# A change to a kernel

A Trainium2 kernel in Tile. Each change is traced through the code before it is run; then its result is given, and at the end why.

## The inputs

From the reference program:

~~~python
D_MODEL = 1024
BATCH = 1
SEQ = 256
DEPTH = 2
GRID_W = 64
CTX_LEN = 256
WIN_H = 8
WIN_W = 16
HD_A = 64
H_A = D_MODEL // 2 // HD_A
H_B = 4
DV_B = D_MODEL // 2 // H_B
DK_B = DV_B // 2
MLSTM_CHUNK = 64
HD_C = 128
H_C = D_MODEL // HD_C
KV_C = max(H_C // 4, 1)
Q_BLOCK = 128
ROPE_THETA = 10000.0
N_EXPERTS = 16
N_GROUPS = 4
EXP_PER_GROUP = N_EXPERTS // N_GROUPS
TOP_K = 2
D_FF_EXPERT = D_MODEL // 2
N_EVEN = (DEPTH + 1) // 2
N_ODD = DEPTH // 2
D_MIX = H_A * HD_A + H_B * DV_B
SIZES_EVEN = (H_A * HD_A, H_A * HD_A, H_A * HD_A,
              H_B * DK_B, H_B * DK_B, H_B * DV_B, H_B * DV_B, 4 * H_B)
D_IN_EVEN = sum(SIZES_EVEN)
SIZES_ODD = (H_C * HD_C, KV_C * HD_C, KV_C * HD_C)
D_IN_ODD = sum(SIZES_ODD)
EPS = 1e-6
NEG_BIG = -1e30
kernel_name = "hybrid_natten_mlstm_gqa_moe_prefix"
_drawn_inputs = setup_inputs
def setup_inputs(seed: int = 0) -> dict:
    key = jax.random.key(seed)
    ks = jax.random.split(key, 32)
    D = D_MODEL
    def nrm(k, shape, scale):
        return jax.random.normal(k, shape, jnp.float32) * scale
    i_b = nrm(ks[13], (N_EVEN, 2, H_B), 0.1)
    f_b = 3.0 + 3.0 * jax.random.uniform(ks[14], (N_EVEN, 2, H_B), jnp.float32)
    mlstm_gate_b = jnp.stack([i_b[:, 0], f_b[:, 0], i_b[:, 1], f_b[:, 1]], axis=1).reshape(N_EVEN, 4 * H_B)
    return {
        "x": nrm(ks[0], (BATCH, SEQ, D), 1.0),
        "c": nrm(ks[1], (BATCH, D), 1.0),
        "ctx": nrm(ks[2], (BATCH, CTX_LEN, D), 1.0),
        "c_ctx": nrm(ks[3], (D,), 1.0),
        "ada_w": nrm(ks[4], (DEPTH, D, 6 * D), 0.5 * D ** -0.5),
        "ada_b": nrm(ks[5], (DEPTH, 6 * D), 0.02),
        "norm_mix_g": 1.0 + nrm(ks[6], (DEPTH, D), 0.05),
        "norm_ffn_g": 1.0 + nrm(ks[7], (DEPTH, D), 0.05),
        "even_w_in": nrm(ks[8], (N_EVEN, D, D_IN_EVEN), D ** -0.5),
        "even_w_out": nrm(ks[9], (N_EVEN, D_MIX, D), D_MIX ** -0.5),
        "na_q_norm_g": 1.0 + nrm(ks[10], (N_EVEN, HD_A), 0.05),
        "na_k_norm_g": 1.0 + nrm(ks[11], (N_EVEN, HD_A), 0.05),
        "na_rpb": nrm(ks[12], (N_EVEN, H_A, 2 * WIN_H - 1, 2 * WIN_W - 1), 0.02),
        "mlstm_gate_b": mlstm_gate_b,
        "mlstm_norm_g": 1.0 + nrm(ks[15], (N_EVEN, H_B * DV_B), 0.05),
        "odd_w_in": nrm(ks[16], (N_ODD, D, D_IN_ODD), D ** -0.5),
        "odd_w_out": nrm(ks[17], (N_ODD, H_C * HD_C, D), (H_C * HD_C) ** -0.5),
        "gqa_q_norm_g": 1.0 + nrm(ks[18], (N_ODD, HD_C), 0.05),
        "gqa_k_norm_g": 1.0 + nrm(ks[19], (N_ODD, HD_C), 0.05),
        "router_w": nrm(ks[20], (D, N_EXPERTS), D ** -0.5),
        "router_b": nrm(ks[21], (N_EXPERTS,), 0.01),
        "exp_w1": nrm(ks[22], (DEPTH, N_EXPERTS, D, D_FF_EXPERT), D ** -0.5),
        "exp_w3": nrm(ks[23], (DEPTH, N_EXPERTS, D, D_FF_EXPERT), D ** -0.5),
        "exp_w2": nrm(ks[24], (DEPTH, N_EXPERTS, D_FF_EXPERT, D), D_FF_EXPERT ** -0.5),
    }
def setup_inputs(seed=0):
    import zlib
    import numpy as np
    out = dict(_drawn_inputs(seed))
    spreads = {}
    factors = {'na_q_norm_g': 8.0,
     'na_k_norm_g': 8.0,
     'na_rpb': 31.159,
     'mlstm_norm_g': 3.077,
     'gqa_q_norm_g': 8.0,
     'gqa_k_norm_g': 8.0}
    for name, (base, spread) in spreads.items():
        noise = np.random.default_rng([zlib.crc32(name.encode()), seed]).standard_normal(out[name].shape)
        drawn = base * np.exp(spread * noise) if base else spread * noise
        out[name] = __import__('jax').numpy.asarray(drawn.astype(out[name].dtype))
    for name, factor in factors.items():
        out[name] = (out[name] * factor).astype(out[name].dtype)
    return out
~~~

## The kernel

This version passes the check below. Parts that the changes do not touch are left out, as marked.

~~~python
import math
from contextlib import ExitStack
import concourse.bass as bass
import concourse.tile as tile
from concourse import mybir
F32 = mybir.dt.float32
F32R = mybir.dt.float32r
I32 = mybir.dt.int32
AF = mybir.ActivationFunctionType
OP = mybir.AluOpType
AX = mybir.AxisListType
PSUM = bass.MemoryType.PSUM
DRAM = bass.MemoryType.DRAM
P = 128
D = 1024
J = D // P
L = 256
S = 256
T = L + S
# ... lines 20 to 22 left out
H_C, HD_C, KV_C = 8, 128, 2
NE = 16
F = 512
EPS = 1e-6
NEG = -1e30
CAP, HALF = 128, 64
# ... lines 29 to 75 left out
def _model(tc, nc, ctx, A, out, dbg):
    V, SC, PE, GP, SY = nc.vector, nc.scalar, nc.tensor, nc.gpsimd, nc.sync
# ... lines 78 to 84 left out
    def wt_(shape, tag, dt=F32):
        pool = cur["late"] if tag in cur.get("lt", ()) else cur["wk"]
        return pool.tile(shape, dt, tag=tag, name=tag, bufs=cur["wb"].get(tag, 1))
# ... lines 88 to 103 left out
    def wtile(src, a, c, pool=None, t=None):
# ... lines 105 to 127 left out
    slots = const.tile([P, P], F32, name="slots")
    GP.iota(slots, pattern=[[1, P]], base=0, channel_multiplier=0, allow_small_or_imprecise_dtypes=True)
# ... lines 130 to 132 left out
    V.tensor_scalar(ident, jp, 0.0, None, op0=OP.is_equal)
# ... lines 134 to 139 left out
    V.tensor_scalar(home, pidx, float(T), None, op0=OP.add)
# ... lines 141 to 144 left out
    V.tensor_scalar(tri, jp, 0.0, None, op0=OP.is_gt)
    maskf = const.tile([P, P], F32, name="maskf")
    V.tensor_scalar(maskf, jp, 0.0, NEG, op0=OP.is_lt, op1=OP.mult)
    maskb = const.tile([P, P], F32, name="maskb")
    V.tensor_scalar(maskb, jp, 0.0, NEG, op0=OP.is_gt, op1=OP.mult)
# ... lines 150 to 157 left out
        V.tensor_scalar(x, src, mul, EPS, op0=OP.mult, op1=OP.add)
# ... lines 159 to 178 left out
    def square_sum(quads, j, tag, held=None):
# ... lines 180 to 195 left out
        n, nb = T, NB
# ... lines 197 to 205 left out
    def ada_tiles(l, g, pool=None):
        src = A["ada_w"][l].rearrange("(j p) c -> p j c", p=P)
        for k in range(J):
            yield wtile(src[:, k:k + 1, g * 2048:(g + 1) * 2048], 1, 2048, pool)
    def ada_group(l, g, tag="ad", tiles=None):
# ... lines 211 to 217 left out
        for v in range(2):
            src = pt.rearrange("p jj (v h r) -> p v h jj r", v=2, h=2)[:, v, :, :, 0:2]
            dst = mod[l][:, 2 * g + v].rearrange("p (h jj) m -> p h jj m", h=2)
# ... lines 221 to 227 left out
    def splitw(w, eng=V):
        a, b = w.shape[1:] if len(w.shape) == 3 else (1, w.shape[1])
        both = []
# ... lines 231 to 233 left out
        hi, lo = both
        SC.copy(hi, w)
        eng.tensor_tensor(lo, w, hi.bitcast(F32), op=OP.subtract)
# ... lines 237 to 262 left out
    def moe_front(l, lat0, A2, pool):
        n0 = lat0 * L
        n, nm = T - n0, 2 - lat0
        nb = n // P
# ... lines 267 to 270 left out
        def step(j):
# ... lines 272 to 291 left out
        def finish(rt, put_row, brow, lgb, counts=None):
# ... lines 293 to 297 left out
            rs = rt.tile([P, nb], F32, name="rs")
            rsqrt(rs, tp[:, :, 0], 1.0 / D, [P, nb])
# ... lines 300 to 306 left out
            R = lambda name, k=NE: rt.tile([P, nb, k], F32, name=name)
            g4 = [P, nb, 4, 4]
            v4 = lambda t: t.rearrange("p b (g e) -> p b g e", g=4)
            score, sel, t0, t1 = R("score"), R("sel"), R("t0"), R("t1")
            for b in range(nb):
                V.scalar_tensor_tensor(t1[:, b, :], tp[:, b, 32:32 + NE], rs[:, b:b + 1], lgb[:, b * P // L, :],
# ... lines 313 to 317 left out
            V.tensor_tensor(sel, score, rb[:, None, :].to_broadcast([P, nb, NE]), op=OP.add)
            rank, gs, grank = R("rank"), R("gs", 4), R("grank", 4)
            msk, pos, wts = R("msk"), R("pos"), R("wts")
            def ranks(dst, src, x, name):
                d = rt.tile([P, x, 4, 4], F32, name="d" + name)
                s4 = [P, x, 4, 4]
                V.tensor_tensor(d, src[:, :, None, :].to_broadcast(s4), src[:, :, :, None].to_broadcast(s4), op=OP.subtract)
                V.tensor_tensor(d, d, below[:, None].to_broadcast(s4), op=OP.is_gt)
                V.tensor_reduce(dst, d, axis=AX.X, op=OP.add)
            m4 = lambda t: t.rearrange("p b (g e) -> p (b g) e", g=4)
            ranks(m4(rank), m4(sel), 4 * nb, "e")
            V.scalar_tensor_tensor(t0, rank, 2.0, sel, op0=OP.is_lt, op1=OP.mult)
            V.tensor_reduce(gs, v4(t0), axis=AX.X, op=OP.add)
# ... lines 331 to 333 left out
            V.scalar_tensor_tensor(v4(msk), v4(rank), 2.0, grank[:, :, :, None].to_broadcast(g4), op0=OP.is_lt, op1=OP.mult)
            mx = R("mx", 1)
            pp = pt_([P, nb, NE], "t")
            for c in range(nb - 1):
                PE.matmul(pp[:, c + 1:, :], lhsT=ones, rhs=msk[:, c:c + 1, :].to_broadcast([P, nb - 1 - c, NE]),
# ... lines 339 to 343 left out
            V.tensor_tensor(t1, score, msk, op=OP.mult)
            V.tensor_reduce(mx, t1, axis=AX.X, op=OP.add)
            V.reciprocal(mx, mx)
            V.tensor_tensor(pos, pp, t0, op=OP.add)
            V.tensor_tensor(wts, t1, mx.to_broadcast([P, nb, NE]), op=OP.mult)
            rows_half(1)
            return pos, wts, msk
        return step, finish
    FIX = 2
    DYN = NE - FIX
    NX = 16
    def ranked(cn, both, lanes, ctl):
        sq_ = [P, DYN, DYN]
        ahead, perm = (both[:, i * DYN * DYN:(i + 1) * DYN * DYN].rearrange("p (r e) -> p r e", r=DYN) for i in range(2))
        key, rank, byrank = (both[:, (2 * DYN + i) * DYN:][:, 0:DYN] for i in range(3))
        V.scalar_tensor_tensor(key, cn[:, FIX:], float(NE), slots[:, 0:DYN], op0=OP.mult, op1=OP.subtract)
        V.tensor_tensor(ahead, key[:, None, :].to_broadcast(sq_), key[:, :, None].to_broadcast(sq_), op=OP.is_gt)
        V.tensor_reduce(rank, ahead, axis=AX.X, op=OP.add)
        V.tensor_tensor(perm, rank[:, None, :].to_broadcast(sq_), slots[:, 0:DYN, None].to_broadcast(sq_), op=OP.is_equal)
        V.tensor_tensor(ahead, perm, slots[:, None, FIX:NE].to_broadcast(sq_), op=OP.mult)
        V.tensor_reduce(byrank, ahead, axis=AX.X, op=OP.add)
# ... lines 365 to 379 stand in the diff
        V.tensor_reduce(lst[:, 0, :], le, axis=AX.X, op=OP.add)
        V.tensor_tensor(le, le, ext[:, None, :].to_broadcast(sq_), op=OP.mult)
        V.tensor_reduce(lst[:, 1, :], le, axis=AX.X, op=OP.add)
        V.tensor_tensor(lst[:, 2, :], slots[:, 0:NX], lst[:, 1, :], op=OP.subtract)
        V.tensor_tensor(le, slots[:, None, 0:NE].to_broadcast(sq_), lst[:, 0, :, None].to_broadcast(sq_), op=OP.is_equal)
        V.tensor_tensor(le, le, cap[:, None, :].to_broadcast(sq_), op=OP.mult)
# ... lines 386 to 393 stand in the diff
                A["exp_w2"][l].rearrange("e (p j) d -> e p j d", p=P))
    below = const.tile([P, 4, 4], F32, name="below")
    V.tensor_tensor(below, slots[:, None, 0:4].to_broadcast([P, 4, 4]), slots[:, 0:4, None].to_broadcast([P, 4, 4]), op=OP.is_lt)
    V.tensor_scalar(below, below, -1.2e-38, None, op0=OP.mult)
    BIG = 6
    BLOCKS = [(0,), (1,), (8, 9), (2,), (3,), (10, 11), (4,), (5,), (12, 13), (6,), (7,), (14, 15)]
    class Stream:
        def __init__(self):
            self.w, self.ctl, self.reg, self.loaded = experts(0), None, {}, {}
            up = lambda i: [(l, x, q) for x in range(2) for q in range(2) for l in BLOCKS[i]]
            down = lambda i: [(l, 2, q) for q in range(2) for l in BLOCKS[i]]
            self.todo = [k for i in range(FIX) for k in up(i)] + [k for i in range(FIX) for k in down(i)]
            for i in range(FIX, len(BLOCKS) + 1):
                self.todo += (up(i) if i < len(BLOCKS) else []) + (down(i - 1) if i > FIX else [])
        def load(self):
            l, x, q = self.todo.pop(0)
            w = self.w[x]
            if l < FIX:
                src = w[l]
            else:
                if l not in self.reg:
                    c = NX + 1 + l
                    self.reg[l] = nc.values_load(self.ctl[0:1, c:c + 1], engines=[mybir.EngineType.SP], min_val=0, max_val=NE - 1)
                src = w[bass.ds(self.reg[l], 1)].rearrange("o p j f -> p (o j) f")
            m = 4 if x < 2 else 2
            self.loaded[l, x, q] = wtile(src[:, m * q:m * q + m, :], m, 2048 // m)
        def take(self, *key):
            while key not in self.loaded:
                self.load()
            return self.loaded[key]
    def moe_rows(finish, shift, rows, yacc, fst, st, rt, ahead1, stream):
        yr = None
        n, nb = T, NB
        w1, w3, w2 = experts(0)
        halves = {}
        def put_row(b, i, tp, r, shift):
            if i == 0:
                halves[b] = wt_([P, D], "xg")
# ... lines 432 to 438 left out
        cn = pt_([P, NE], "pj")
        def counts(msk):
            for b in range(nb):
                PE.matmul(cn, lhsT=ones, rhs=msk[:, b, :], start=(b == 0), stop=(b == nb - 1))
        pos, wts, msk = finish(rt, put_row, *shift, counts)
# ... lines 444 to 451 left out
        aux = rt.tile([P, nb, NE, 4], F32R, name="aux")
        lpos, lwts = rt.tile([P, nb, NE], F32, name="lpos"), rt.tile([P, nb, NE], F32, name="lwts")
        GP.memset(aux[:, :, :, 3].bitcast(F32), 0.0)
        def put_aux(aux, pos, wts):
            m = pos.shape[-1]
            SC.copy(aux[:, :, :, 1], wts)
            V.tensor_tensor(aux[:, :, :, 2], wts, aux[:, :, :, 1].bitcast(F32), op=OP.subtract)
            V.tensor_tensor(aux[:, :, :, 0], pcol[:, :, None].to_broadcast([P, nb, m]), pos, op=OP.subtract)
        put_aux(aux[:, :, 0:FIX], pos[:, :, 0:FIX], wts[:, :, 0:FIX])
# ... lines 461 to 478 left out
        ahead, source = [], parts()
        def part():
            while len(ahead) <= LOOK and None not in ahead:
                ahead.append(next(source, None))
            return ahead.pop(0)
        def one_hot(i):
            ls = BLOCKS[i]
            m = len(ls)
            src = (pos if i < FIX else lpos)[:, :, ls[0]:ls[0] + m, None]
            oh = wt_([P, nb, P], "oh", F32R)
            V.tensor_tensor(oh.rearrange("p b (l r) -> p b l r", l=m), slots[:, None, None, 0:P // m].to_broadcast([P, nb, m, P // m]),
                            src.to_broadcast([P, nb, m, P // m]), op=OP.is_equal)
            return oh
        def slot_rows(oh, auxcol, idx, we, m=1):
            tb = pt_([P, 4 * m], "ad")
            for b in range(nb):
                PE.matmul(tb, lhsT=oh[:, b], rhs=auxcol(b), start=(b == 0), stop=(b == nb - 1))
            for i in range(m):
                s = slice(P // m * i, P // m * (i + 1))
                V.tensor_scalar(idx[s], tb[s, 4 * i:4 * i + 1], home[s], None, op0=OP.add)
                V.tensor_reduce(we[s], tb[s, 4 * i + 1:4 * i + 3], axis=AX.X, op=OP.add)
            return tb
        def way_back(ohs, back):
            bp = pt_([P, T], "pj")
            for b in range(nb):
                PE.transpose(bp[:, b * P:(b + 1) * P], ohs[:, b].bitcast(F32), ident)
            SC.copy(back, bp)
        def gather(idx, tag="xg"):
            xg = wt_([P, D], tag)
            GP.indirect_dma_start(out=xg, out_offset=None, in_=rows[:, :],
                                  in_offset=bass.IndirectOffsetOnAxis(ap=idx[:, :1], axis=0))
            return xg
        def scatter(ys, idx):
            GP.indirect_dma_start(out=yacc[:, :], out_offset=bass.IndirectOffsetOnAxis(ap=idx[:, :1], axis=0),
                                  in_=ys, in_offset=None, compute_op=OP.add)
        def table(i):
            l, m = BLOCKS[i][0], len(BLOCKS[i])
            IDX[i], WE[i] = wt_([P, 1], "idx", I32), wt_([P, 1], "we")
            oh = one_hot(i)
            tb = slot_rows(oh, lambda b: aux[:, b, l:l + m, :], IDX[i], WE[i], m)
            if m == 2:
                IDX2[i] = wt_([HALF, 1], "idx2", I32)
                V.tensor_tensor(IDX2[i], tb[HALF:, 4:5], home[HALF:], op=OP.add)
            if i:
                XG[i] = gather(IDX[i])
# ... lines 524 to 531 left out
        def x_turn(i):
            if is_small(i):
                XH[i] = wt_([P, J, P], "xh")
            else:
                XH[i], XL[i] = wt_([P, J, P], "xh", F32R), wt_([P, J, P], "xl", F32R)
# ... lines 537 to 541 left out
        def x_first(oh):
            XH[0], XL[0] = wt_([P, J, P], "xh", F32R), wt_([P, J, P], "xl", F32R)
            for h in range(2):
                xt = pt_([P, 4, P], "a")
                for j in range(4):
                    for b in range(nb):
                        PE.matmul(xt[:, j, :], lhsT=halves[b][:, (4 * h + j) * P:(4 * h + j + 1) * P], rhs=oh[:, b].bitcast(F32),
                                  start=(b == 0), stop=(b == nb - 1))
                if h == 0:
                    SC.activation(nothing, xt[:, 0, 0:1], AF.Silu)
                done = x_split(0, h, xt)
            return done
        def two_halves(out, lhsT, rhs, start, stop):
            with_last = PE.matmul(out[HALF:], lhsT=lhsT[:, HALF:], rhs=rhs[1], start=start, stop=stop)
            with tc.issue_after(with_last.ins):
                PE.matmul(out[0:HALF], lhsT=lhsT[:, 0:HALF], rhs=rhs[0], start=start, stop=stop)
        def up(i):
            H13[i] = []
            for x in range(2):
                h_ = pt_([P, F], "o")
# ... lines 562 to 570 left out
                for kk in range(4):
                    hi, lo = part()
                    for k in (2 * kk, 2 * kk + 1):
                        PE.matmul(h_, lhsT=XH[i][:, k, :], rhs=hi[:, k % 2, :], start=(k == 0), stop=False)
                        PE.matmul(h_, lhsT=XH[i][:, k, :], rhs=lo[:, k % 2, :], start=False, stop=False)
                        PE.matmul(h_, lhsT=XL[i][:, k, :], rhs=hi[:, k % 2, :], start=False, stop=(k == J - 1))
        def silu_product(ac, h1, h3):
            chunks = lambda t: t.rearrange("p (q k) -> p k q", k=4)
            a = ac.rearrange("p (k q) -> p k q", k=4)
            SC.activation(a, chunks(h1), AF.Silu)
            V.tensor_tensor(a, a, chunks(h3), op=OP.mult)
        def gated(i):
            AC[i] = wt_([P, F], "ac")
# ... lines 584 to 596 left out
        def down_(i):
# ... lines 598 to 600 left out
            for k in range(4):
                if is_small(i):
                    ws = [stream.take(l, 2, k // 2)[:, k % 2, :] for l in BLOCKS[i]]
                else:
                    hi, lo = part()
                for c in range(2):
# ... lines 607 to 610 left out
                    PE.matmul(yp[c], lhsT=AH[i][:, k, :], rhs=hi[:, s], start=(k == 0), stop=False)
                    PE.matmul(yp[c], lhsT=AH[i][:, k, :], rhs=lo[:, s], start=False, stop=False)
                    PE.matmul(yp[c], lhsT=AL[i][:, k, :], rhs=hi[:, s], start=False, stop=(k == 3))
                yield
            if i in DIR:
                Y[i] = wt_([P, D], "ys" if i < DIR[-1] else "xh", F32R), wt_([P, D], "xg", F32R)
# ... lines 617 to 620 left out
            elif is_small(i):
                ys = [wt_([P, D], "ys")[0:HALF] for _ in range(2)]
                for c in range(2):
                    s = slice(c * 512, (c + 1) * 512)
                    SC.activation(ys[0][:, s], yp[c][0:HALF], AF.Copy, scale=WE[i][0:HALF])
                    V.tensor_tensor(ys[1][:, s], yp[c][HALF:], WE[i][HALF:, 0:1].to_broadcast([HALF, 512]), op=OP.mult)
                scatter(ys[0], IDX[i][0:HALF])
                scatter(ys[1], IDX2[i])
            else:
                ys = wt_([P, D], "ys")
                for c in range(2):
                    SC.activation(ys[:, c * 512:(c + 1) * 512], yp[c], AF.Copy, scale=WE[i])
                scatter(ys, IDX[i])
            yield
        def residual0(j, ps):
            for m in range(2):
                s = slice(m * L, (m + 1) * L)
                V.scalar_tensor_tensor(XT[:, j, s], ps[:, s], mod[0][:, 5, j, m:m + 1], XT[:, j, s], op0=OP.mult, op1=OP.add)
        oh0 = table(0)
        nx = NX
        ctl = rt.tile([1, nx + 1 + NE], I32, name="ctl")
        stream.ctl = ctl
        space = wt_([P, F], "ac")
        rank, perm = ranked(cn, space, ((FIX, 0, DYN),), ctl)
        cap = rt.tile([P, NE], F32, name="cap")
# ... lines 646 to 666 stand in the diff
            V.tensor_copy(px, pos[:, :, bass.ds(e, 1)].rearrange("p b o -> p (b o)"))
            V.tensor_scalar(px, px, off, None, op0=OP.subtract)
            wx = fb.tile([P, nb], F32, name="wx0")
            V.tensor_copy(wx, wts[:, :, bass.ds(e, 1)].rearrange("p b o -> p (b o)"))
            axx = fb.tile([P, nb, 1, 4], F32R, name="axx")
            V.memset(axx.bitcast(F32), 0.0)
            put_aux(axx, px[:, :, None], wx[:, :, None])
            idx, we = fb.tile([P, 1], I32, name="idxf"), fb.tile([P, 1], F32, name="wef")
            ohs = wt_([P, nb, P], "oh", F32R)
            V.tensor_tensor(ohs, slots[:, None, :].to_broadcast([P, nb, P]), px[:, :, None].to_broadcast([P, nb, P]), op=OP.is_equal)
            slot_rows(ohs, lambda b: axx[:, b, 0, :], idx, we)
# ... lines 678 to 684 stand in the diff
                    PE.transpose(xt[:, j, :], xg[:, (4 * i + j) * P:(4 * i + j + 1) * P], ident)
                V.tensor_copy(xs[:, 4 * i:4 * i + 4], xt)
            hh = []
            for wsrc in (w1, w3):
                src = wsrc[bass.ds(e, 1)].rearrange("o p j f -> p (o j) f")
# ... lines 690 to 696 stand in the diff
                        PE.matmul(h_, lhsT=xs[:, k, :], rhs=w[:, i, :], start=(k == 0), stop=(k == J - 1))
            ac = wt_([P, F], "ac")
            silu_product(ac, *hh)
            at = pt_([P, 4, P], "pj")
            for k in range(4):
                PE.transpose(at[:, k, :], ac[:, k * P:(k + 1) * P], ident)
            as_ = wt_([P, 4, P], "ah")
            V.tensor_copy(as_, at)
# ... lines 705 to 711 stand in the diff
                              start=(k == 0), stop=(k == 3))
            ys = wt_([P, D], "ys")
            SC.activation(ys[:, 0:512], yp[0], AF.Copy, scale=we)
            V.tensor_scalar(ys[:, 512:], yp[1], we, None, op0=OP.mult)
            for j in range(J):
                o = pt_([P, T], "a")
# ... lines 718 to 725 stand in the diff
            V.tensor_scalar(second, second.bitcast(F32), float(-HALF), None, op0=OP.add)
            for _ in range(PRE, LOOK + 1):
                ahead.append(next(source))
            for i in range(2, LEAD):
                table(i)
        n_ = len(BLOCKS)
        for i in range(n_ + 1):
            if i < n_:
# ... lines 734 to 736 left out
            if i == n_ - 1:
                backs = wt_([P, 2, T], "xg", F32R)
# ... lines 739 to 772 left out
        quads, held = pt_([P, T], "ad"), {}
        tags = ("a", "a", "o", "o", "pj", "t", "t", "a")
        for j0, j1 in ((0, 6), (6, 8)):
# ... lines 776 to 780 left out
            for j in range(j0, j1):
                sums(j)
                residual0(j, acc[j])
                square_sum(quads, j, "hi", held)
        return quads
    def moe_chip(finish, shift, fst, rt, rowp):
        n, nb = S, S // P
        w1, w3, w2 = experts(1)
        r_hi = rowp.tile([P, nb, D], F32R, name="r_hi")
        r_lo = rowp.tile([P, nb, D], F32R, name="r_lo")
        def put_row(b, i, tp, r, shift):
            t = wt_([P, F], "ac").rearrange("p (k q) -> p k q", k=J)
            hi, lo = halves_of(r_hi[:, b], i), halves_of(r_lo[:, b], i)
            V.scalar_tensor_tensor(t, tp, r, shift, op0=OP.mult, op1=OP.add)
            SC.copy(hi, t)
            GP.tensor_tensor(lo, t, hi.bitcast(F32), op=OP.subtract)
        cn = pt_([P, NE], "ad")
        def counts(msk):
            for b in range(nb):
                PE.matmul(cn, lhsT=ones, rhs=msk[:, b, :], start=(b == 0), stop=(b == nb - 1))
        pos, wts, msk = finish(rt, put_row, *shift, counts)
        fst.close()
        fb = fst.enter_context(tc.tile_pool(name="fb1", bufs=1, reuse_waits="tile"))
# ... lines 804 to 807 left out
        for t in acc:
            PE.matmul(t, lhsT=zero, rhs=zero[:, None, :].to_broadcast([P, 4, P]), start=True, stop=False, skip_group_check=True)
        QUART = HALF // 2
        MED = 5
        LAST = FIX + 1 + MED
# ... lines 813 to 815 left out
        OH, X = {}, {}
# ... lines 817 to 851 left out
        def up_small(h, xs, load):
            for half in range(2):
                ws = [[load(), load()] for _ in xs]
                for i in range(4):
                    k = 4 * half + i
                    side_by_side((h, 2 * c + e, xs[e][:, k, :], ws[e][c][:, i, :], k == 0, k == J - 1)
                                 for e in range(2) for c in range(2))
        def gated(h):
            ac = wt_([P, F], "ac")
            chunks = lambda t: t.rearrange("p (q k) -> p k q", k=4)
            a = ac[64:128].rearrange("p (k q) -> p k q", k=4)
            SC.activation(a, chunks(h[0:64]), AF.Silu)
            V.tensor_tensor(a, a, chunks(h[64:128]), op=OP.mult)
            return ac
        def a_turn(ac):
            at = pt_([P, 4, HALF], "ad")
            for k in range(4):
                PE.transpose(at[:, k, :], ac[64:128, k * P:(k + 1) * P], ident[64:128, 64:128])
            a = wt_([P, 4, HALF], "at")
# ... lines 871 to 874 left out
        def down_pair(both, load, shared):
            y = [pt_([P, 512], "o") for _ in range(2)]
            ws = {(q, i): load() for q in range(2) for i in range(2 - shared)}
            for q, c in [(q, c) for c in range(2) for q in range(2)]:
                ws.setdefault((q, 1), ws[q, 0])
                for k in (2 * q, 2 * q + 1):
                    for i, a in enumerate(both):
# ... lines 882 to 901 left out
        def weighted(ys, we):
            yh, yl = (wt_([P, D], t, F32R) for t in ("yh", "yl"))
            for c, y in enumerate(ys):
# ... lines 905 to 917 left out
        def pass_tiles():
            ex = {}
            def of(w, p):
                return w[p] if p < FIX else w[bass.ds(ex[p], 1)].rearrange("o p j f -> p (o j) f")
            for es in GROUPS:
                es = [e for e in es if e != FIX + 1]
                for e in es:
                    if e >= FIX:
                        c = nx + 1 + e
                        ex[e] = nc.values_load(ctl[0:1, c:c + 1], engines=[mybir.EngineType.SP], min_val=0, max_val=NE - 1)
                small = es[0] >= SMALL0
                for e, q in [(e, q) for q in range(2) for e in es] if small else [(e, q) for e in es for q in range(2)]:
                    for w in (w1, w3):
                        yield of(w, e)[:, 4 * q:4 * q + 4, :], 4, F
                for q in range(2):
                    for e in es:
                        yield (of(w2, e)[:, 2 * q:2 * q + 2, :], 2, D) if e != LAST else (of(w2, e)[:, :, q * 512:(q + 1) * 512], 4, 512)
        tiles, early = pass_tiles(), []
        load = lambda: early.pop(0) if early else wtile(*next(tiles))
        srcs = [next(tiles) for _ in range(12)]
        early.extend(wtile(*src) if i not in (XS, YT) else None for i, src in enumerate(srcs))
        if XS < 12:
            early[XS] = wtile(*srcs[XS], t=wt_([P, 2048], "x"))
        if YT < 12:
            early[YT] = [wtile(srcs[YT][0][:, i:i + 1], 1, D, t=wt_([P, D], t)) for i, t in enumerate(("yh", "yl"))]
        R = lambda name, *k: rt.tile([P, *k], F32, name=name)
        nx = NX
        ctl = rt.tile([1, nx + 1 + LANES], I32, name="ctl")
        RANKS = ((FIX, 0, 1), (FIX + 2, 1, MED), (SMALL0, MED + 1, DYN - 1 - MED))
        rank, perm = ranked(cn, wt_([P, F], "ac"), RANKS, ctl)
        sq_ = [P, DYN, DYN]
        pw, pr = R("pw", 2, nb, 32), R("pwr", 2, nb, DYN)
        y = wt_([P, T], "y")
        pt = y[:, 0:nb * DYN * DYN].rearrange("p (b r e) -> p b r e", b=nb, r=DYN)
        V.memset(pw, FAR)
        for t, src in enumerate((pos, wts)):
            for b in range(nb):
                V.tensor_tensor(pt[:, b], perm, src[:, b, None, FIX:].to_broadcast(sq_), op=OP.mult)
            V.tensor_reduce(pr[:, t], pt, axis=AX.X, op=OP.add)
            V.tensor_copy(pw[:, t, :, 0:FIX], src[:, :, 0:FIX])
        for l, r, m in RANKS:
            V.tensor_copy(pw[:, :, :, l:l + m].rearrange("p t b l -> p (t b) l"), pr[:, :, :, r:r + m].rearrange("p t b l -> p (t b) l"))
        V.tensor_copy(pw[:, 1, :, FIX + 1], pw[:, 1, :, FIX])
        V.tensor_scalar(pw[:, 0, :, FIX + 1], pw[:, 0, :, FIX], float(HALF), None, op0=OP.subtract)
        V.tensor_scalar(pw[:, 0], pw[:, 0], 1e3, None, op0=OP.min)
        first = pick(pos, (range(FIX), HALF))
        for _ in first:
            pass
        pp = pt_([32, S], "ad")
        for b in range(nb):
            PE.transpose(pp[:, b * P:(b + 1) * P], pw[:, 0, b, :], ident)
        SC.copy(posT[0:32], pp)
        cap, big = R("cap", NE), R("big", DYN)
        V.memset(cap, float(HALF))
# ... lines 972 to 978 stand in the diff
            wp = pt_([P, S + 1], "ad")
            w = QUART if small else HALF
            for c in range(P // w):
                e = es[c % m]
                oh, i = OH[e]
                for b in range(nb):
                    PE.matmul(wp[w * c:w * c + w, S:], lhsT=oh[:, b, i].bitcast(F32), rhs=pw[:, 1, b, e:e + 1],
                              start=(b == 0), stop=(b == nb - 1))
            row = wt_([P, P], "row", F32R)
            r = P // w // m
            V.tensor_copy(row.rearrange("p (r m w) -> p r m w", r=r, m=m),
                          ident[:, None, es[0]:es[0] + m, None].to_broadcast([P, r, m, w]))
# ... lines 991 to 999 left out
        def later():
            at_ = pw[:, 0]
            yield from pick(at_, (range(9, 13), QUART), (range(2, 4), HALF))
            yield from pick(at_, (range(4, 6), HALF), (range(13, 17), QUART))
            yield from pick(at_, (range(6, SMALL0), HALF))
        dst = out.rearrange("(j p) t -> p j t", p=P)
        def residual1(j, ps):
            V.scalar_tensor_tensor(XT[:, j, L:], ps, mod[1][:, 5, j, 1:2], XT[:, j, L:], op0=OP.mult, op1=OP.add)
# ... lines 1008 to 1014 stand in the diff
                V.tensor_copy(px, pos[:, :, bass.ds(e, 1)])
                V.tensor_scalar(px, px, off, None, op0=OP.subtract)
                wx = fb.tile([P, nb, 1], F32, name="wx")
                V.tensor_copy(wx, wts[:, :, bass.ds(e, 1)])
                oh = fb.tile([P, nb, HALF], F32R, name="ohf")
                x = wt_([P, J, HALF], "y")
                V.tensor_tensor(oh, slots[:, None, 0:HALF].to_broadcast([P, nb, HALF]), px.to_broadcast([P, nb, HALF]), op=OP.is_equal)
                for _ in picked(oh, x, HALF):
# ... lines 1023 to 1028 left out
                spread(wp, lambda b: px[:, b, :].to_broadcast([P, P]), nb)
                we = fb.tile([P, 1], F32, name="wef")
# ... lines 1031 to 1034 left out
                s1, s3, s2 = (w[bass.ds(e, 1)].rearrange("o p j f -> p (o j) f") for w in (w1, w3, w2))
                ex = [w[bass.ds(e, 1)].rearrange("o p j f -> p (o j) f") for w in (w1, w3, w2)]
                srcs = [(w[:, 4 * q:4 * q + 4, :], 4, F) for q in range(2) for w in ex[0:2]]
                srcs += [(ex[2][:, 2 * q:2 * q + 2, :], 2, D) for q in range(2)]
                load = lambda: wtile(*srcs.pop(0))
                h = pt_([P, F], "o")
                up([h], [x], load)
                y = down_one(a_turn(gated(h)), load)
                ys = wt_([P, F], "ac")
                SC.activation(ys, y, AF.Copy, scale=we)
                for j in range(J):
                    o = pt_([P, S], "a")
                    PE.matmul(o, lhsT=ys[:, j % 4 * P:(j % 4 + 1) * P], rhs=back[:, j // 4, :], start=True, stop=True)
                    residual1(j, o)
                SY.dma_start(dst, XT[:, :, L:])
        AHEAD = [(2, 2), (1, 1), (1, 1), (0, 0), (2, 2)] + [(0, 0)] * 4
        picks, prev = later(), None
        for es in GROUPS:
            shared, small = FIX in es, es[0] >= SMALL0
            acs = []
            if shared:
                hs = [pt_([P, F], "o") for _ in es]
                up(hs, [X[e] for e in es], load)
                acs = [gated(h) for h in hs]
                put_back(*prev, False)
            else:
                for e in es[0:1] if small else es:
                    h = pt_([P, F], "o")
                    if small:
                        up_small(h, [X[e] for e in es], load)
                    else:
                        up([h], [X[e]], load)
# ... lines 1067 to 1074 left out
            if len(es) == 2:
                if not small:
                    ats.append(a_turn(acs[1]))
                ys = [down_small(ats[0], load)] if small else down_pair(ats, load, shared)
                for _ in range(after):
                    next(picks)
                prev = (*weighted(ys, we), backs)
        yh, yl = (wt_([P, F], t, F32R) for t in ("yh", "yl"))
# ... lines 1083 to 1091 left out
        for j0 in (0, 4):
# ... lines 1093 to 1096 left out
            for j in range(j0, j0 + 4):
                residual1(j, acc[j // 2][:, j % 2, :])
                if j % 2:
                    SY.dma_start(dst[:, j - 1:j + 1, :], XT[:, j - 1:j + 1, L:])
        further()
    m0 = ExitStack()
    zp = m0.enter_context(tc.tile_pool(name="zp", bufs=1, reuse_waits="tile"))
# ... lines 1104 to 1141 left out
        V.tensor_tensor(h_lo[j], y, h_hi[j].bitcast(F32), op=OP.subtract)
    xst.close()
    at = ExitStack()
# ... lines 1145 to 1149 left out
    def mm3(ps, hi, lo, xhi, xlo, first, last, flip=False):
        f = (lambda a, b, **k: PE.matmul(ps, lhsT=b, rhs=a, **k)) if flip else (lambda a, b, **k: PE.matmul(ps, lhsT=a, rhs=b, **k))
        f(hi, xhi, start=first, stop=False)
        f(lo, xhi, start=False, stop=False)
        f(hi, xlo, start=False, stop=last)
    first = [pt_([P, T], t) for t in ("pj", "o")]
    for k in range(J):
        for ps, (hi, lo) in zip(first, parts):
            mm3(ps, hi[:, k, :], lo[:, k, :], h_hi[k], h_lo[k], k == 0, k == J - 1)
    def proj_fm(w, m, tag="pj"):
        hi, lo = splitw(w[:, :, m * P:(m + 1) * P])
# ... lines 1161 to 1164 left out
    def proj_tm(c0, put):
        ps = [pt_([P, 512], t) for t in ("pj", "o", "a", "o")]
        for kk in range(4):
# ... lines 1168 to 1170 left out
            hi, lo = splitw(w[:, i0:i0 + 2, :])
# ... lines 1172 to 1220 left out
    def attention(pr):
        nb_ = ap.tile([P, 2, 6, 64], F32, tag="nab", name="nab", bufs=2)
        SY.dma_start(nb_, A["nabias"][:, 2 * pr:2 * pr + 2])
        for lat in range(2):
# ... lines 1225 to 1254 left out
            if not lat:
                both = zp.tile([P, 2, T], F32R, tag="qz", name="oa", bufs=5)
# ... lines 1257 to 1266 left out
    def gates():
# ... lines 1268 to 1272 left out
        for r in range(2):
            src = wg.rearrange("p j (r fi x) -> p j r fi x", r=2, fi=2)[:, :, r]
            hi, lo = (t.rearrange("p j (fi r x) -> p j r fi x", fi=2, r=2)[:, :, r, :, 0:4] for t in (ghi, glo))
# ... lines 1276 to 1280 left out
        V.tensor_scalar(gz, ps, gbias, None, op0=OP.add)
# ... lines 1282 to 1286 left out
        V.tensor_scalar(b_, a_, 1.0, None, op0=OP.add)
        V.tensor_scalar(c_, b_, -1.0, None, op0=OP.add)
        V.tensor_tensor(c_, a_, c_, op=OP.subtract)
        SC.activation(a_, b_, AF.Ln)
        V.reciprocal(b_, b_)
        V.tensor_tensor(c_, c_, b_, op=OP.mult)
        V.tensor_tensor(a_, a_, c_, op=OP.add)
# ... lines 1294 to 1303 left out
        V.tensor_tensor_scan(fc, one, lf, 0.0, op0=OP.mult, op1=OP.add)
# ... lines 1305 to 1338 left out
        V.tensor_scalar(jp, ones, dep, 0.0, op0=OP.mult, op1=OP.mult)
# ... lines 1340 to 1397 left out
    def mlstm_tail(h):
# ... lines 1399 to 1401 left out
        num, rds = [], []
# ... lines 1403 to 1431 left out
        V.tensor_tensor(t, tp, mo[h], op=OP.mult)
# ... lines 1433 to 1435 left out
        V.tensor_tensor(om_lo[h], t, om_hi[h].bitcast(F32), op=OP.subtract)
# ... lines 1437 to 1443 left out
    def out_part(xs, k0, nk, tags):
        for m in range(J):
# ... lines 1446 to 1448 left out
            hi, lo = splitw(w[:, :, m * P - c0:m * P - c0 + P])
# ... lines 1450 to 1475 left out
    frp = fst.enter_context(tc.tile_pool(name="fr0", bufs=1, side="right", reuse_waits="tile"))
    stream0 = Stream()
    A2, B2 = affine(0, 3, "ffn")
    step, finish = moe_front(0, 0, A2, frp)
# ... lines 1480 to 1491 left out
    rt = st.enter_context(tc.tile_pool(name="rt0", bufs=1, reuse_waits="tile"))
    wk = st.enter_context(tc.tile_pool(name="ew0", bufs=2, reuse_waits="tile"))
# ... lines 1494 to 1546 left out
        V.tensor_scalar(dst, ps, g, None, op0=OP.mult)
# ... lines 1548 to 1557 left out
        V.tensor_tensor(d, d, t, op=OP.add)
    def heads(todo, tags, other=iter(())):
# ... lines 1560 to 1569 left out
        for i, h in enumerate(todo):
            q = h < H_C
            dst, t0 = (q1[h], L) if q else (k1[:, h - H_C, :], 0)
# ... lines 1573 to 1588 left out
    def values():
        w = first_w[1280]
        ps = [pt_([P, 256], t) for t in ("pj", "o", "ad", "o")]
        for half in range(2):
            hi, lo = splitw(w[:, 4 * half:4 * half + 4, :])
# ... lines 1594 to 1625 left out
    def out_half1(k0):
        for c in range(2):
            w = wtile(w_out1[:, k0:k0 + 4, c * 512:(c + 1) * 512], 4, 512)
            for m in range(4):
                hi, lo = splitw(w[:, :, m * P:(m + 1) * P])
# ... lines 1631 to 1669 left out
    frp = fst.enter_context(tc.tile_pool(name="fr1", bufs=1, side="right", reuse_waits="tile"))
    A2, B2 = affine(1, 3, "ffn")
    *_, shift = moe_shift(1, 1, frp, "pj", B2)
    step, finish = moe_front(1, 1, A2, frp)
# ... lines 1674 to 1679 left out
    rt = st.enter_context(tc.tile_pool(name="rt1", bufs=1, reuse_waits="tile"))
# ... lines 1681 to 1750 left out
~~~

## The check

Each version is built for the chip and then run in the instruction-level simulator with its race detector on. The run must end, and the outputs must be finite and agree with the reference within bounds. A version can fail by a data race, a semaphore race, a deadlock, NaN or inf, wrong values, a read of memory that it has not written, or a refusal by the build. The simulator fills memory that was never written with NaN and refuses most reads of bytes that still belong to an earlier tile. Tile gives a tile its slot at its first write; tiles of one tag take their slots in the order in which the code first writes them, while other ready work may be reordered; a deadlock over slots is found when the kernel is built.

## Change 1, to the kernel above

~~~diff
--- before.py
+++ after.py
@@ -365,15 +365,17 @@
         for l, r, m in lanes:
             V.tensor_copy(ctl[:, NX + 1 + l:][:, 0:m], byrank[0:1, r:r + m])
         return rank, perm
-    def blocks_beyond(rt, cn, cap, step, n, y, ctl):
-        R = lambda name, *k: rt.tile([P, *k], F32, name=name)
-        over, ext, inc, lst = R("over", NE), R("ext", NE), R("inc", NE), R("lst", 3, NX)
+    def blocks_beyond(rt, cn, cap, step, n, ctl):
+        over, ext, inc = (rt.tile([P, NE], F32, name=name) for name in ("over", "ext", "inc"))
         V.tensor_tensor(over, cn, cap, op=OP.subtract)
         V.tensor_scalar(ext, over, 0.0, None, op0=OP.is_gt)
         for k in range(1, n // step):
             V.scalar_tensor_tensor(ext, over, float(k * step), ext, op0=OP.is_gt, op1=OP.add)
         V.tensor_tensor_scan(inc, ones[:, 0:NE], ext, 0.0, op0=OP.mult, op1=OP.add)
         V.tensor_copy(ctl[:, NX:NX + 1], inc[0:1, NE - 1:NE])
+        return ext, inc
+    def block_list(pool, ext, inc, cap, step, y):
+        lst, num = pool.tile([P, 3, NX], F32, name="lst"), pool.tile([1, NX], I32, name="num")
         le = y[:, 0:NX * NE].rearrange("p (x e) -> p x e", e=NE)
         sq_ = [P, NX, NE]
         V.tensor_tensor(le, inc[:, None, :].to_broadcast(sq_), slots[:, 0:NX, None].to_broadcast(sq_), op=OP.is_le)
@@ -386,8 +388,8 @@
         V.tensor_reduce(lst[:, 1, :], le, axis=AX.X, op=OP.add)
         V.scalar_tensor_tensor(lst[:, 2, :], lst[:, 2, :], float(step), lst[:, 1, :], op0=OP.mult, op1=OP.add)
         V.tensor_scalar(lst[:, 0, :], lst[:, 0, :], float(NE - 1), None, op0=OP.min)
-        V.tensor_copy(ctl[:, 0:NX], lst[0:1, 0, :])
-        return lst
+        V.tensor_copy(num, lst[0:1, 0, :])
+        return lst, num
     def experts(l):
         return (A["exp_w1"][l].rearrange("e (p j) f -> e p j f", p=P),
                 A["exp_w3"][l].rearrange("e (p j) f -> e p j f", p=P),
@@ -646,21 +648,16 @@
         V.memset(cap, float(CAP))
         V.tensor_scalar(cap[:, FIX:], rank, BIG - 0.5, float(CAP - HALF), op0=OP.is_lt, op1=OP.mult)
         V.tensor_scalar(cap[:, FIX:], cap[:, FIX:], float(HALF), None, op0=OP.add)
-        y = wt_([P, T], "y")
-        lst = blocks_beyond(rt, cn, cap, CAP, n, y, ctl)
-        for dst, src in ((lpos, pos), (lwts, wts)):
-            for b in range(0, nb, 2):
-                t = y[:, 0:2 * DYN * DYN].rearrange("p (b r e) -> p b r e", b=2, r=DYN)
-                for i in range(2):
-                    V.tensor_tensor(t[:, i], perm, src[:, b + i, None, FIX:].to_broadcast([P, DYN, DYN]), op=OP.mult)
-                V.tensor_reduce(dst[:, b:b + 2, FIX:], t, axis=AX.X, op=OP.add)
+        ext, inc = blocks_beyond(rt, cn, cap, CAP, n, ctl)
+        turned0 = x_first(oh0)
         for _ in range(PRE):
             ahead.append(next(source))
         todo = nc.values_load(ctl[0:1, nx:nx + 1], min_val=0, max_val=nx)
         est = ExitStack()
         fb = est.enter_context(tc.tile_pool(name="fb0", bufs=1, reuse_waits="tile"))
         with tc.For_i(0, todo, 1) as it:
-            e = nc.values_load(ctl[0:1, bass.ds(it, 1)], min_val=0, max_val=NE - 1)
+            lst, num = block_list(fb, ext, inc, cap, CAP, wt_([P, T], "y"))
+            e = nc.values_load(num[0:1, bass.ds(it, 1)], min_val=0, max_val=NE - 1)
             off = fb.tile([P, 1], F32, name="off")
             V.tensor_copy(off, lst[:, 2, bass.ds(it, 1)])
             px = fb.tile([P, nb], F32, name="px")
@@ -678,7 +675,7 @@
             xg = gather(idx, "hi")
             back = wt_([P, T], "y")
             way_back(ohs, back)
-            xs = wt_([P, J, P], "xh")
+            xs = wt_([P, 1024], "hi").rearrange("p (j r) -> p j r", j=J)
             for i in range(2):
                 xt = pt_([P, 4, P], "a")
                 for j in range(4):
@@ -690,7 +687,7 @@
                 h_ = pt_([P, F], "o")
                 hh.append(h_)
                 for kk in range(4):
-                    w = wt_([P, 1024], ("xl", "ys")[kk % 2]).rearrange("p (a b) -> p a b", a=2)
+                    w = wt_([P, 1024], ("lo", "ys")[kk % 2]).rearrange("p (a b) -> p a b", a=2)
                     SY.dma_start(w, src[:, 2 * kk:2 * kk + 2, :])
                     for i in range(2):
                         k = 2 * kk + i
@@ -705,7 +702,7 @@
             src = w2[bass.ds(e, 1)].rearrange("o p j d -> p (o j) d")
             yp = [pt_([P, 512], "t") for _ in range(2)]
             for k in range(4):
-                w = wt_([P, D], ("xl", "ys")[k % 2])
+                w = wt_([P, D], ("lo", "ys")[k % 2])
                 SY.dma_start(w, src[:, k, :])
                 for c in range(2):
                     PE.matmul(yp[c], lhsT=as_[:, k, :], rhs=w[:, c * 512:(c + 1) * 512],
@@ -718,8 +715,14 @@
                 PE.matmul(o, lhsT=ys[:, j * P:(j + 1) * P], rhs=back, start=True, stop=True)
                 residual0(j, o)
         est.close()
-        turned0 = x_first(oh0)
         table(1)
+        y = wt_([P, T], "y")
+        for dst, src in ((lpos, pos), (lwts, wts)):
+            for b in range(0, nb, 2):
+                t = y[:, 0:2 * DYN * DYN].rearrange("p (b r e) -> p b r e", b=2, r=DYN)
+                for i in range(2):
+                    V.tensor_tensor(t[:, i], perm, src[:, b + i, None, FIX:].to_broadcast([P, DYN, DYN]), op=OP.mult)
+                V.tensor_reduce(dst[:, b:b + 2, FIX:], t, axis=AX.X, op=OP.add)
         with tc.issue_after(turned0.ins):
             put_aux(aux[:, :, FIX:], lpos[:, :, FIX:], lwts[:, :, FIX:])
             second = aux[:, :, FIX + BIG:, 0].rearrange("p b (i l) -> p b i l", l=2)[:, :, :, 1]
@@ -972,7 +975,7 @@
         V.tensor_scalar(big, rank, float(MED), float(QUART), op0=OP.is_le, op1=OP.mult)
         V.tensor_scalar(cap[:, FIX:], rank, 0.0, float(HALF), op0=OP.is_equal, op1=OP.mult)
         V.scalar_tensor_tensor(cap[:, FIX:], big, float(QUART), cap[:, FIX:], op0=OP.add, op1=OP.add)
-        lst = blocks_beyond(rt, cn, cap, HALF, n, y, ctl)
+        ext, inc = blocks_beyond(rt, cn, cap, HALF, n, ctl)
         def way(es):
             m = len(es)
             small = es[0] >= SMALL0
@@ -1008,7 +1011,8 @@
         def further():
             todo = nc.values_load(ctl[0:1, nx:nx + 1], min_val=0, max_val=nx)
             with tc.For_i(0, todo, 1) as it:
-                e = nc.values_load(ctl[0:1, bass.ds(it, 1)], min_val=0, max_val=NE - 1)
+                lst, num = block_list(fb, ext, inc, cap, HALF, wt_([P, T], "y"))
+                e = nc.values_load(num[0:1, bass.ds(it, 1)], min_val=0, max_val=NE - 1)
                 off = fb.tile([P, 1], F32, name="off")
                 V.tensor_copy(off, lst[:, 2, bass.ds(it, 1)])
                 px = fb.tile([P, nb, 1], F32, name="px")
~~~

### Trace

1. Hunks in order.
 - `blocks_beyond` loses `y` and `lst`. It keeps `over`, `ext`, `inc` in `rt`, writes `ctl[:, NX:NX+1]` and returns `ext, inc`.
 - `block_list` is new: `lst` [P, 3, 16] F32 and `num` [1, 16] I32 from a given pool, with scratch in `y`.
 - Its tail writes `num` where `ctl[:, 0:NX]` was written.
 - Layer 0: `x_first(oh0)` moves ahead of the loop, the list is built inside the loop, and the `lpos`/`lwts` work moves past the loop and `table(1)`.
 - The fallback's `xs` goes from tag `"xh"` to `"hi"`; its weights go from `"xl"` to `"lo"`, twice.
 - Layer 1 gets the same split, with `block_list(fb, ...)` inside `further`.

2. Names and operands of `block_list`.
 - It reads `ext`, `inc`, `cap`, `slots`. `ext` is written by the `is_gt` and the following `scalar_tensor_tensor`; `inc` by the scan; `cap` by the memset and two scalar ops in layer 0, and by the memset plus column writes in layer 1. All come before either loop.
 - `le` is y[:, 0:256] of 512 columns, viewed as 16 by 16. The broadcasts are [P, 16, 16] with NX = NE = 16.
 - `lst[:, 0, :]`, then `[:, 1, :]`, then `[:, 2, :]` are written before use, and row 2 gets its step product in the shown line.
 - `num` is one row starting at partition 0, and `lst[0:1, 0, :]` also starts there. It is an F32 to I32 copy of integers at most 15, so the conversion is exact.
 - `le` lies entirely in SBUF and Vector reads two SBUF tensors there, all starting at partition 0. No quadrant mismatch arises.

3. Does anything still read `ctl[0:16]`, which is no longer written?
 - `Stream.load` reads `c = NX + 1 + l` with l >= 2, so columns 19 to 32. `ranked` writes those with `byrank[0:1, r:r+m]` for lane (2, 0, 14): columns 19 through 32.
 - Layer 1 reads `nx + 1 + e`, also past 16. The count is column 16, written in `blocks_beyond`.
 - Both former readers of 0:16 now take `num[0:1, bass.ds(it, 1)]`. `todo` is bounded by 16, so `it` tops out at 15, the last column of `num`.

4. First, middle and last trips of the layer 0 loop. In trip 0, Vector fills `num`, each engine loads `e` and `off` takes `lst[:, 2, 0]`. Trip 7 rebuilds identical lists, because `ext`, `inc` and `cap` are never written in the body, and uses column 7. Trip 15 uses column 15. The write of `num` in trip k+1 against register loads in trip k is separated by the back edge, which has barriers by default. With `todo` = 0 nothing reads `num` or `lst` after the loop.

5. Tag `"y"` in the body. `block_list` takes `wt_([P, T], "y")`, whose last use is the final reduce from `le`; `lst` holds the result in `fb`. Only afterwards does `way_back(ohs, back)` write the next `"y"` tile. In layer 1 the next one is `x = wt_([P, J, HALF], "y")`, 8*64 = 512 floats, equal to T. With a single slot both sequences advance: the earlier tile's readers all precede the later first write. The layer 0 `y` for the lanes is first written after the loop, when `back` is finished.

6. `x_first` before the loop.
 - It reads `halves[b]` and `oh0`. `oh0 = table(0)` is earlier, and `halves` were filled by `finish`.
 - It writes XH[0] and XL[0] in `"xh"` and `"xl"`, which now stay live until `up(0)`, across the loop. That is why the body cannot use these tags, and it no longer does: `xs` is `"hi"`, the weights `"lo"` and `"ys"`.
 - PSUM: `xt` is tag `"a"` and is read by `x_split` before the loop takes `"a"` again. `cn` in `"pj"` has its last read in `over`, ahead of the body's `way_back` on `"pj"`.

7. Can `"hi"` hold what the body asks? `xg = gather(idx, "hi")` is [P, 1024]; `xs` is another 1024. The eight transposes read `xg` while `xs` is written, so two slots must be free beside the PRE tiles in `ahead`. For `"lo"` one is needed beside PRE. A part's `hi` is 2*512 floats, the same size. After the loop `for _ in range(PRE, LOOK + 1)` adds more parts, so the tag likely holds at least LOOK + 1 tiles. Two are free if PRE is at most LOOK - 1. PRE, LOOK and the counts are in left-out lines; the printed shape makes room likely.

8. Does `perm` survive the loop? It is a view of `space = wt_([P, F], "ac")`, columns 196 to 391. Its last reader was before the loop. Now `V.tensor_tensor(t[:, i], perm, ...)` stands after it, while the body has `ac = wt_([P, F], "ac")`. If `"ac"` has one slot in layer 0, the body's first write of `ac` waits for a release that only comes after the loop: a slot deadlock at build. With two slots the body uses the other. The count is `cur["wb"].get(tag, 1)`, whose table is left out. Layer 1 holds two at once in `acs = [gated(h) for h in hs]`, so at least two likely exist there; for layer 0 no printed line forces two. This stays open.

9. `rank` shares that tile, but its last read is for `cap`, before the loop. In layer 1 `perm` is consumed before `further`, so the question does not recur.

10. After the loop.
 - `table(1)` has i = 1 < FIX, so `one_hot` reads `pos` and `slot_rows` reads `aux[:, b, 1:2, :]`, the latter ready through `put_aux(aux[:, :, 0:FIX], ...)`. It needs no `lpos`.
 - `gather` into `"xg"` needs a slot of `halves`, whose readers in `x_first` are now done.
 - Then `lpos`/`lwts` columns 2..15 are written for b = 0 and 2, all four blocks, and `put_aux(aux[:, :, FIX:], ...)` reads them. `table(2)` onward follows. The order closes.

11. `with tc.issue_after(turned0.ins)` now names an instruction ahead of the loop. The edge points backward in program order, so it makes no cycle; being already met, it should have no effect. The loop's back edge has barriers. Whether the builder objects to an edge over a loop is not stated by the Trainium skill.

12. Loop effects on XT and space. `residual0` updates XT in the body; `x_first` reads only `halves` and `oh0`, so the move changes no values. Space: `rt` loses `lst` (192 bytes a partition) and each `fb` gains 192 + 64, a small growth.

13. Weighing. Values, indices and the zero-trip case all hold. The riskiest access is the post-loop read of `perm` in `"ac"` across a body that writes another `"ac"`, followed by the two `"hi"` tiles beside the prefetched parts. Either would appear as a slot deadlock at build if the hidden counts are tight. No printed line shows they are. The renaming to `"hi"` and `"lo"` fits the live ranges. The forecast is a pass with real doubt, deadlock being the alternative.

Verdict before the run: it passes the check (chance of passing: 62 in 100).

### Result

The version deadlocked.

~~~text
DeadlockException: Deadlock detected!
Tile lo_3495 (needed by I-3407, BassTileLoopBlock from kernel.py::658) is waiting for a slot of tag 'lo' (without tag= or offset=, a tile's tag is its name) of pool 'ew0' (bufs=4); only 2 of that tag's slots are held (by lo_3383, lo_3387), but this control-flow block can't start until as many are free as its body uses.
If the tiles on a line above must be live at the same time, raise bufs= for their tag or give some of them another tag.
  line 1751, in kernel: with _tile.TileContext(nc) as tc:
~~~

## Trying a fix

The loop at line 658 cannot start. Pool `ew0` has 4 slots of tag `lo`, and `lo_3383` and `lo_3387` hold 2, likely the low halves of the PRE parts in `ahead`, kept for use after the loop. The body names six `lo` tiles: kk = 0 and 2 for both `w1` and `w3`, then k = 0 and 2 of the down product. They rotate over all four slots, and only two are free. Step 7 counted one live tile. The change set this off by renaming `"xl"` to `"lo"`. The body must name at most two `lo` tiles: one reused weight tile and one holding `xs`, whose move also returns `hi` to its former demand. The same hazard exists for `"ac"`: `perm` now lives across the loop while the body asks for another. `ac` can use the bytes of the finished `xs`.

~~~diff
--- before.py
+++ after.py
@@ -676,5 +676,6 @@
             back = wt_([P, T], "y")
             way_back(ohs, back)
-            xs = wt_([P, 1024], "hi").rearrange("p (j r) -> p j r", j=J)
+            spare, wl = wt_([P, 1024], "lo"), wt_([P, 1024], "lo")
+            xs = spare.rearrange("p (j r) -> p j r", j=J)
             for i in range(2):
                 xt = pt_([P, 4, P], "a")
@@ -688,10 +689,10 @@
                 hh.append(h_)
                 for kk in range(4):
-                    w = wt_([P, 1024], ("lo", "ys")[kk % 2]).rearrange("p (a b) -> p a b", a=2)
+                    w = (wt_([P, 1024], "ys") if kk % 2 else wl).rearrange("p (a b) -> p a b", a=2)
                     SY.dma_start(w, src[:, 2 * kk:2 * kk + 2, :])
                     for i in range(2):
                         k = 2 * kk + i
                         PE.matmul(h_, lhsT=xs[:, k, :], rhs=w[:, i, :], start=(k == 0), stop=(k == J - 1))
-            ac = wt_([P, F], "ac")
+            ac = spare[:, 0:F]
             silu_product(ac, *hh)
             at = pt_([P, 4, P], "pj")
@@ -703,5 +704,5 @@
             yp = [pt_([P, 512], "t") for _ in range(2)]
             for k in range(4):
-                w = wt_([P, D], ("lo", "ys")[k % 2])
+                w = wt_([P, D], "ys") if k % 2 else wl
                 SY.dma_start(w, src[:, k, :])
                 for c in range(2):
~~~

The body now names two `lo` tiles, and the message shows exactly two of four slots free. Its `hi` demand is the one tile of the passing kernel, and it takes no `ac` slot beside `perm`. Rewrites of `wl` and `spare` wait for their earlier readers by Tile's tracking. The margin on `lo` is zero, and another tag's shortage or trouble with the edge from `turned0` over the loop may have been hidden, but the known demands fit. Chance of passing: 77 in 100.

The patched version passed the check.

The run confirms that two `lo` tiles in the body fit; on a chip it was not run. The patch cures the fault for the check. Each load into `wl` now waits for that tile's earlier readers. "The same hazard exists for `"ac"`" is too strong: that tag's count is left out and no run tested it, so that hunk is a guess, as is the `hi` relief.

## Why change 1 failed

The deciding rule comes from the message: a control-flow block starts only when as many slots are free as its body takes for its own tiles. Here the tiles fetched before the loop and read only after it stay held while the loop waits. In the kernel that passed first, prefetched parts were also held across the loop. That `lo_3383` and `lo_3387` are the low halves of those parts is inferred, since `parts` and `PRE` stand in left-out lines. The body's weights did not compete with them because they used `"xl"`, which `x_first` did not yet occupy.

On a chip. The build stops while the instructions are being ordered, so no program exists and nothing reaches a chip.

The trace in hindsight. Step 7 went wrong: "For `"lo"` one is needed beside PRE." It counted tiles live at one moment, as if the body's tiles could take turns in one slot, and compared that with LOOK + 1. Counting the body's `wt_` calls beside the tiles taken by `range(PRE)` would have raised the question for `"lo"`, though `PRE` and the tag's count stand in left-out lines and only the message gives the numbers. Step 6 listed the renaming to `"lo"` merely as a way off the busy tags, and step 13's "fits the live ranges" repeats the error.

Step 8 followed `perm` in `"ac"` across the same kind of body. That is the right shape of fault in a tag the message does not name. It was not run on its own: the patched version takes the body's `ac` from `spare`, so its pass does not say whether `"ac"` had a second slot.

To carry over. When a change renames tags inside a Tile loop body, or moves a tile's last reader past the loop, count the tiles of each tag that the body takes and the tiles of that tag held across the loop. Tiles in the body can take turns in a slot, so the body never uses more slots than the tag has. The block starts only when the slots its body takes for its own tiles are free, so counting peak live tiles inside the body is not enough.
